# A change to a kernel

A Trainium2 kernel in raw Bass. Each change is traced through the code before it is run; then its result is given, and at the end why.

## The inputs

From the reference program:

~~~python
D_MODEL = 1024
BATCH = 1
SEQ = 1024
DEPTH = 1
CTX_LEN = 256
GRID_W = 64
CHUNK = 64
EPS = 1e-6
GLA_HEADS = 4
GLA_DK = 64
GLA_DV = 128
GLA_INNER = GLA_HEADS * GLA_DV
GLA_RANK = 16
GLA_GATE_NORM = 16.0
SSD_HEADS = 8
SSD_P = 64
SSD_N = 64
SSD_GROUPS = 2
SSD_INNER = SSD_HEADS * SSD_P
SSD_CONV_DIM = SSD_INNER + 2 * SSD_GROUPS * SSD_N
CONV_K = 3
D_MIX = GLA_INNER + SSD_INNER
D_FF = -(-8 * D_MODEL // (3 * 256)) * 256
PROJ_SIZES = (GLA_HEADS * GLA_DK, GLA_HEADS * GLA_DK, GLA_INNER, GLA_INNER, 2 * GLA_RANK,
              SSD_INNER, SSD_CONV_DIM, 2 * SSD_HEADS)
D_IN_PROJ = sum(PROJ_SIZES)
PROJ_SPLITS = tuple(int(s) for s in np.cumsum(PROJ_SIZES)[:-1])
DEPTH_2 = 2
N_META = 16
POOL_WIDTH = D_MODEL // 2
POOL_WINDOWS = (2, 4, 8, 16)
POOL_GROUPS = len(POOL_WINDOWS)
POOL_GROUP_DIM = POOL_WIDTH // POOL_GROUPS
N_HEADS = 8
QK_NOPE_DIM = 64
QK_ROPE_DIM = 32
QK_HEAD_DIM = QK_NOPE_DIM + QK_ROPE_DIM
V_HEAD_DIM = 64
MLA_WIDTH = N_HEADS * V_HEAD_DIM
def setup_inputs(seed=0):
    out = dict(first_inputs(seed))
    for name, value in second_inputs(seed + 1).items():
        if name != "x":
            out[name + "_2"] = value
    return out
def setup_inputs(seed=0):
    import zlib
    import numpy as np
    out = dict(_drawn_inputs(seed))
    spreads = {}
    factors = {'ctx': 2.94,
     'c_ctx': 4.583,
     'conv_b': 5.998,
     'gla_bg_f': 3.611,
     'gla_bg_b': 3.731,
     'meta_tokens_2': 6.7,
     'norm_gain_2': 8.0,
     'pool_scale_2': 8.0,
     'q_a_norm_gain_2': 8.0,
     'kv_a_norm_gain_2': 8.0,
     'w_q_b_2': 3.538,
     'q_norm_gain_2': 8.0,
     'k_norm_gain_2': 8.0}
    for name, (base, spread) in spreads.items():
        noise = np.random.default_rng([zlib.crc32(name.encode()), seed]).standard_normal(out[name].shape)
        drawn = base * np.exp(spread * noise) if base else spread * noise
        out[name] = __import__('jax').numpy.asarray(drawn.astype(out[name].dtype))
    for name, factor in factors.items():
        out[name] = (out[name] * factor).astype(out[name].dtype)
    return out
~~~

## The kernel

This version passes the check below. Parts that the changes do not touch are left out, as marked.

~~~python
import concourse.bass as bass
from concourse import mybir
from contextlib import ExitStack
ALU = mybir.AluOpType
ACT = mybir.ActivationFunctionType
AX = mybir.AxisListType
F32 = mybir.dt.float32
F32R = mybir.dt.float32r
BF16 = mybir.dt.bfloat16
I32 = mybir.dt.int32
NCTX, NLAT, NT = 256, 1024, 1280
NM = 16
# ... lines 13 to 67 left out
class Count:
    complete = False
    def __init__(self, sem):
        self.sem, self.n, self.at, self.said = sem, 0, {}, set()
    def up(self, *step, by=1):
        self.n += by
        if step:
            self.mark(*step)
        return self.sem, by
# ... lines 77 to 79 left out
        self.at[step] = self.n
    def __getitem__(self, step):
        step = step if isinstance(step, tuple) else (step,)
        return self.sem, self.at[step] if Count.complete else self.at.get(step, 1)
# ... lines 84 to 90 left out
        self.engine, self.ins = engine, ins
    def then_inc(self, sem, by):
        if self.ins is not None:
            self.ins.then_inc(sem, by)
        self.engine.last = (sem, self.engine.raised.get(sem.num, 0) + by)
        self.engine.raised[sem.num] = self.engine.last[1]
class Engine:
    def __init__(self, e=None):
        self.e, self.seen, self.raised, self.last = e, {}, {}, None
    def wait_ge(self, sem, v):
        if v > self.seen.get(sem.num, 0):
            self.seen[sem.num] = v
            if self.e is not None:
                self.e.wait_ge(sem, v)
# ... lines 105 to 108 left out
    def matmul(self, out, w, x, start, stop):
        return Issued(self, self.e and self.e.matmul(out, w, x, start=start, stop=stop, skip_group_check=True))
    def transpose(self, out, a, ident):
        return Issued(self, self.e and self.e.transpose(out, a, ident))
# ... lines 113 to 120 left out
    def copy(self, out, a):
        e = self.own()
        return Issued(self, e and e.copy(out, a))
# ... lines 124 to 126 left out
    def tensor_tensor(self, out, a, b, op):
        e = self.own()
        return Issued(self, e and e.tensor_tensor(out, a, b, op))
# ... lines 130 to 153 left out
    def dma_start(self, out, in_):
        return IssuedDma(self.e and self.e.dma_start(out, in_))
class IssuedDma:
    def __init__(self, ins):
        self.ins = ins
    def then_inc(self, sem, by):
        if self.ins is not None:
            self.ins.then_inc(sem, by)
class Banks:
    def __init__(self):
        self.of = {}
# ... lines 165 to 171 left out
    def take(self, key, count, *step, n=1, align=1, among=range(8)):
        ring = tuple(among)
        k = self.k.get(ring, 0) % len(ring)
        while k + n > len(ring) or k % align:
            k = (k + 1) % len(ring)
        self.k[ring] = k + n
        b = ring[k]
        self.of[key] = b
        free = [self.leave[b + i] for i in range(n) if self.leave[b + i] is not None]
        for i in range(n):
            self.leave[b + i] = (count, step)
        return b, [c[s] for c, s in free]
class Weights:
# ... lines 185 to 187 left out
        self.seq, self.half, self.by, self.last, self.count = [], [], {}, {}, 0
# ... lines 189 to 192 left out
    def take(self, key, name, i, raw, count, *step):
        u = self.u
        self.u += 1
        if u == len(self.seq):
            self.seq.append((name, i, raw))
            self.half.append(self.count)
            self.count += not raw
        assert self.seq[u] == (name, i, raw)
        self.last[key] = u
        self.by[u] = (count, step)
        return u
# ... lines 204 to 235 left out
def act_weights(e, W, upto):
    while W.hi_u <= min(upto, len(W.seq) - 1):
# ... lines 238 to 245 left out
        e.copy(W.halves(u)[0], W.staged(u)).then_inc(*W.hi.up(u))
# ... lines 247 to 261 left out
def pe_gemm(e, W, bank, psum, key, name, units, rhs, nch, N, done, count, M=128, among=range(8), each=False, cuts=None):
    bs = [bank.take((key, ci), count, key, ci, among=among) for ci in range(nch)]
    k0 = UNITS[name][units[0]][0]
    for n, i in enumerate(units):
# ... lines 266 to 270 left out
        for ka, kb in zip(cuts or (0, nk), (cuts or (0, nk))[1:]):
            for ci, (b, free) in enumerate(bs):
# ... lines 273 to 276 left out
                for k in range(ka, kb):
# ... lines 278 to 283 left out
                    if each and ci == nch - 1 and k < nk - 1:
                        ins.then_inc(*done.up("row", key, k))
# ... lines 286 to 302 left out
class Stage:
    def __init__(self, K, name):
        self.pe, self.act, self.dve, self.pool = (K.sig(f"{name}_{q}") for q in ("pe", "act", "dve", "pool"))
# ... lines 306 to 308 left out
def mixer(K):
    nc, I, W, bank, psum, C, R, P = K.nc, K.I, K.W, K.bank, K.psum, K.C, K.R, K.P
    mod, aff, idb, eps = K.mod, K.aff, K.idb, K.eps
    EPSC, ONEC = eps[:, 0:1], eps[:, 1:2]
    RS, ZS, YS = K.RS, K.ZS, K.YS
    smod, sproj, sssd, sgla = K.smod, K.sproj, K.sssd, K.sgla
# ... lines 315 to 317 left out
    with ExitStack() as fk:
        fk.enter_context(nc.sbuf_tensor("below_halves", [128, 23312], F32))
        hh = fk.enter_context(nc.sbuf_tensor("hh", [128, 8, 512], F32R))
        hl = fk.enter_context(nc.sbuf_tensor("hl", [128, 8, 512], F32R))
    with ExitStack() as fk:
        fk.enter_context(nc.sbuf_tensor("below_junk", [128, 14608], F32))
# ... lines 324 to 338 left out
    def at(off, *shape):
        return cut(mx, off, shape)
    def rb(r, kt, N):
        return r[:, None, :].broadcast_to([128, kt, N])
    cst1, row1 = at(0, 6, 128), at(768, ROW1)
    C.update({n: cst1[:, i, :] for i, n in enumerate(CONSTS[2:])})
    R.update({n: row1[:, a:b] for n, (a, b) in ROWS.items() if b <= ROW1})
# ... lines 346 to 351 stand in the diff
    xtk = at(13584, 10, 512)
    dA, dx, al, ecf = at(18704, 10, 16), at(18864, 160), at(19024, 16), at(19040, 10, 16)
    wsf, eto, et2 = at(19200, 10, 16), at(19360, 10, 16), at(19520, 10, 2, 4)
    SS, SG = at(19600, 2, 8, 256), at(36266, 2, 2, 8, 128)
    esc, tot = at(23696, 4, 10), at(23736, 4, 10)
    btk, xw, wga = at(27872, 10, 128), at(29152, 3, 512), mx[0:64, 31504:32016]
    rf, Eb, dtm = at(23776, 2, 8, 128), at(25824, 3, 8, 128), at(28896, 2, 8, 128)
    zt, ys, yb = at(30944, 3, 512), at(32480, 3, 512), at(34016, 2, 512)
    og, sm = at(35040, 2, 512), at(36064, 3, 4)
# ... lines 361 to 363 left out
    gtk = [at(o, 512) for o in (30688, 32016, 32528)] + [cut(stage, o, (512,)) for o in (0, 512)]
    for i_, n_ in enumerate(LEVELS):
        C[n_] = lvc[:, i_, :]
    att, ytk, sm4 = at(11048, 2, 2, 8, 128), at(15144, 2, 512), at(16168, 2, 8)
    with ExitStack() as fk:
        fk.enter_context(nc.sbuf_tensor("below_outputs", [128, 16640], F32))
        K.yhl = [[fk.enter_context(nc.sbuf_tensor(f"y{ch}_{n}", [128, 8, 512], F32R)) for n in ("hi", "lo")]
                 for ch in range(2)]
    dd, qe = at(28928, 2, 1024), at(30976, 2, 2, 512)
    qc = (at(24832, 2, 2, 512), at(33024, 2, 2, 512))
# ... lines 374 to 379 stand in the diff
    gin, gin2 = K.sig("gate_weights"), K.sig("levels_in")
    rd = [K.sig(f"r_in{i}") for i in range(4)]
    rd = [rd[i] for i in (0, 1, 0, 1, 0, 1, 2, 3)]
    K.yd = [K.sig(f"y_in{i}") for i in range(2)]
    def xp(m):
# ... lines 385 to 390 stand in the diff
            *cload.up("ctx", by=16))
        e.dma_start(cbuf[:, :], I["row"][:, c0:c0 + 1024].broadcast_to([128, 1024])).then_inc(*cload2.up("lat", by=16))
    def act_consts(e):
        cst = I["cst"].rearrange("p (a b) -> p a b", b=128)
        c0 = ROWS["c"][0]
        e.dma_start(K.cst[:, :, :], cst[:, 0:2, :]).then_inc(*consts.up(by=16))
        e.dma_start(K.par[:, :], I["par"]).then_inc(*consts.up(by=16))
        e.dma_start(cst1[:, :, :], cst[:, 2:len(CONSTS), :]).then_inc(*consts.up(by=16))
# ... lines 399 to 404 stand in the diff
        e.memset(eps[:, 1:2], 1.0).then_inc(*G.up("eps"))
        e.memset(xbc[:, :, :], 0.0).then_inc(*G.up())
        e.memset(xpx[:, :, :], 0.0).then_inc(*G.up())
        e.memset(xpc[:, :, :], 0.0).then_inc(*G.up())
        e.memset(ld[32:64, :], 1.0).then_inc(*G.up("zero"))
    def act_mod(e):
        A = smod.act
        act_consts(e)
        e.wait_ge(*cload["ctx"])
        e.activation(cbuf2[:, :], cbuf2[:, :], ACT.Silu).then_inc(*A.up("cc"))
# ... lines 415 to 420 stand in the diff
        e.wait_ge(*W.land[u % W.NS][u])
        if ctx:
            e.wait_ge(*smod.act["cc"])
            e.dot(junk[:, :], w, cbuf2[:, :], mod[:, 48 + m:49 + m]).then_inc(*D.up())
        e.wait_ge(*smod.act["c"])
        e.dot(junk[:, :], w, cbuf[:, :], mod[:, m:m + 1]).then_inc(*D.up("wm", m))
# ... lines 427 to 447 stand in the diff
    CONV_A = [(m, "a", part) for m in range(6) for part in range(3)]
    CONV_B = [(m, "b", part) for m in range(6) for part in range(3)]
    acc_a, acc_c = at(9000, 2, 448), at(9896, 2, 256)
    def proj_ticks(ch):
        plan = [[] for n in range(11 + 12)]
        if ch < 2:
            for i, s in enumerate(NORM):
                plan[i + (0 if ch else 2)].append(("norm", ch + 1, s))
        if ch == 1:
            for m in range(5):
                plan[3 + m].append(("conv", m, "c", 0))
            for i, c in enumerate(CONV_A):
                plan[6 + i * 14 // len(CONV_A)].append(("conv", *c))
        if ch == 2:
            for i, c in enumerate(CONV_B):
# ... lines 463 to 479 left out
    def take_rows(rows):
        for m in rows:
            W.take(("wm", m), "wm", m, True, K.late, "wm", m)
    def late_row(e, m):
        dve_mod_row(e, m, K.late, False)
    W.rows = late_row
    def pe_root(e, ch):
        N = chunks[ch][2]
        b, free = bank.take(("root", ch), sproj.act, "root", ch)
        for f in free:
            e.wait_ge(*f)
        e.wait_ge(*sproj.dve["sum", ch])
        e.matmul(psum[:, b, 0:N], C["ones"], tmp[:, 0, 0:N], True, True).then_inc(*sproj.pe.up("root", ch))
    def pe_steps(e, kk):
        T, A, D = sssd.pe, sssd.act, sssd.dve
# ... lines 495 to 503 left out
        if kk == 2:
# ... lines 505 to 508 left out
            for d in range(2):
                a_ = dA[:, :, d * 8:d * 8 + 8]
                e.matmul(psum[:, b, d * 80:d * 80 + 80], C["le" if d == 0 else "ge"], a_, True, True)
                e.matmul(psum[:, b, 160 + d * 80:240 + d * 80], C["gt" if d == 0 else "lt"], a_, True, True)
                ins = e.matmul(psum[:, b, 320 + d * 80:400 + d * 80], C["ones"], a_, True, True)
            ins.then_inc(*T.up("cums"))
    def act_steps(e, kk):
        T, A, D = sssd.pe, sssd.act, sssd.dve
# ... lines 517 to 532 left out
    def dve_steps(e, kk):
        T, A, D = sssd.pe, sssd.act, sssd.dve
# ... lines 535 to 546 left out
        if kk == 3:
            e.wait_ge(*A["eto"])
            e.tensor_tensor(wsf, wsf, dtk, ALU.mult).then_inc(*D.up())
            for d in range(2):
                e.tensor_copy(et2[0:64, :, d, :], eto[0:64, :, d * 8:d * 8 + 4]).then_inc(*D.up())
                e.tensor_copy(et2[64:128, :, d, :], eto[64:128, :, d * 8 + 4:d * 8 + 8]).then_inc(*D.up())
# ... lines 553 to 559 stand in the diff
                for s in tick():
                    if s == ("norm", ch + 1, "root"):
                        pe_root(e, ch + 1)
            def rhs(ci, k):
                return hh[:, k, 0:N], hl[:, k, 0:N], D["lo", ch, k]
            gemms = proj_gemms(ch)
            for n, key in enumerate(gemms):
# ... lines 567 to 569 left out
                beside()
            for half in range(3 if ch else 1):
                nt = N // 128
                bs = [bank.take(("tok", ch, half, t), A, "tok", ch, half, t) for t in range(nt)]
                for kk in range(4):
                    u = W.take(("tok", ch, half, kk), "wi", (14, 10, 18)[half] + kk, False, T, "unit", W.u)
# ... lines 576 to 578 left out
                    for t, (b, free) in enumerate(bs):
# ... lines 580 to 595 left out
                    beside()
# ... lines 597 to 607 left out
    def act_proj(e):
        T, D, A, G = sproj.pe, sproj.dve, sproj.act, sproj.pool
        def step(s):
            if s[0] == "conv":
                m, kind, part = s[1:]
                bias = P["convb"][:, m:m + 1]
# ... lines 614 to 629 left out
            elif what == "root":
                e.wait_ge(*T["root", ch])
                e.activation(rsd[:, 0:N], psum[:, bank.of["root", ch], 0:N], ACT.Sqrt, scale=1.0 / 1024,
                             bias=EPSC).then_inc(*A.up("root", ch))
            elif what[:3] == "aff":
                k = int(what[3])
                a, b = (aff[:, 0, :], mod[:, 0:8]) if ch else (aff[:, 1, :], mod[:, 48:56])
                e.wait_ge(*D["mul", ch, k // 4])
                for j in (k, k + 1):
# ... lines 639 to 644 stand in the diff
            step(("norm", 0, s))
        ring = 0
        def act_row(ch, k):
            N = chunks[ch][2]
# ... lines 649 to 651 left out
            e.copy(hh[:, k, 0:N], tmp[:, k, 0:N]).then_inc(*A.up("hi", ch, k))
        for ch, (src, s0, N, base) in enumerate(chunks):
# ... lines 654 to 656 left out
            for key in proj_gemms(ch):
# ... lines 658 to 661 left out
                if name == "wl":
                    e.copy(ld[0:48, base:base + N], ps[0:48]).then_inc(*A.up(key, 0))
                elif m < 6 and ch:
                    r0 = 1 + s0 // 64
                    dst = xp(m).rearrange("p (r c) -> p r c", c=66)[:, r0:r0 + 8, 1:65]
                    e.copy(dst, ps.rearrange("p (r c) -> p r c", c=64)).then_inc(*A.up(key, 0))
# ... lines 668 to 675 left out
            for half in range(3 if ch else 1):
# ... lines 677 to 686 left out
                for t in range(N // 128):
                    ps = psum[:, bank.of["tok", ch, half, t], :]
                    e.wait_ge(*T["tok", ch, half, t])
                    if half == 0:
                        e.copy(vt[:, base // 128 + t, :], ps).then_inc(*A.up("tok", ch, half, t))
# ... lines 692 to 698 left out
    def dve_proj(e):
        T, D, A = sproj.pe, sproj.dve, sproj.act
        def step(s):
            if s[0] == "conv":
                m, kind, part = s[1:]
                if kind == "c":
                    acc = acc_c[:, m % 2]
                    for dx_ in range(3):
                        v, wc = xpc[:, m, dx_:dx_ + 256], P["convw"][:, m * 9 + 3 + dx_:m * 9 + 4 + dx_]
# ... lines 708 to 719 left out
                for tap in range(part * 3, part * 3 + 3):
                    v = img[:, r0 + tap // 3:r1 + tap // 3, tap % 3:tap % 3 + 64]
                    wc = P["convw"][:, m * 9 + tap:m * 9 + tap + 1]
# ... lines 723 to 736 left out
            if what == "sum":
# ... lines 738 to 740 left out
                D.mark("sum", ch)
            elif what == "rec":
                e.wait_ge(*A["root", ch])
                e.reciprocal(rsd[:, 0:N], rsd[:, 0:N]).then_inc(*D.up("rec", ch))
            elif what[:3] == "mul":
                h = int(what[3])
                ks = slice(h * 4, h * 4 + 4)
# ... lines 748 to 754 stand in the diff
        dve_mod(e, beside)
        def dve_row(ch, k):
            N = chunks[ch][2]
            if ch:
# ... lines 759 to 762 left out
        for ch, (src, s0, N, base) in enumerate(chunks):
# ... lines 764 to 782 left out
    def pool_proj(e):
        T, D, A, G = sproj.pe, sproj.dve, sproj.act, sproj.pool
        ring = 0
        def load(ch):
            src, s0, N, base = chunks[ch]
            if ch:
                e.wait_ge(*D["mul", ch - 1, 1])
            e.dma_start(xin[:, :, 0:N], I[src].rearrange("(k p) t -> p k t", p=128)[:, :, s0:s0 + N]).then_inc(
                *xd.up(ch, by=16))
# ... lines 792 to 798 stand in the diff
                e.wait_ge(*D["mul", 2, 1])
                e.dma_start(wga, I["wga"]).then_inc(*gin.up("wga", by=16))
            if ch:
                for scratch in (RS, ZS):
                    for t in range(4):
# ... lines 804 to 823 left out
    def pe_gates(e, *tiles):
        T, D = sgla.pe, sgla.dve
        for t in tiles:
            k, free = bank.take(("g", t), D, "gtk", t, among=HIGH)
# ... lines 828 to 831 left out
    def pe_sums(e, *tiles):
        T, A, D = sgla.pe, sgla.act, sgla.dve
        for t in tiles:
            k, free = bank.take(("cum", t), A, "cum", t, among=HIGH if t < 5 else HIGH[2:])
# ... lines 836 to 843 left out
        b, free = bank.next(among)
# ... lines 845 to 848 left out
    def pe_ssd(e):
        T, A, D, G = sssd.pe, sssd.act, sssd.dve, sssd.pool
        e.wait_ge(*sproj.act["end"])
        def turn(t):
# ... lines 853 to 947 left out
        T, A, D = sgla.pe, sgla.act, sgla.dve
# ... lines 949 to 957 left out
        T, A = sgla.pe, sgla.act
# ... lines 959 to 963 left out
    def act_ssd(e):
        T, A, D, G = sssd.pe, sssd.act, sssd.dve, sssd.pool
        sproj.all_end(e)
        for t in TURNS:
            e.wait_ge(*T["xt", t])
            e.copy(xtk[:, t, :], psum[:, bank.of["xt", t], :]).then_inc(*A.up("xt", t))
# ... lines 970 to 973 left out
        for r in range(13):
# ... lines 975 to 979 left out
            if j < 8:
# ... lines 981 to 983 left out
                for h in range(8):
                    e.activation(dt1[:, h, :], C["ge"], ACT.Copy, scale=dtk[:, t, 8 + h:9 + h]).then_inc(*A.up())
# ... lines 986 to 1005 left out
            if 0 <= j < 8:
# ... lines 1007 to 1009 left out
                e.copy(og[:, j % 2], psum[:, bank.of["T", j], :]).then_inc(*A.up("og", j))
        A.mark("end")
    def dve_gates(e, b):
        T, A, D = sgla.pe, sgla.act, sgla.dve
# ... lines 1014 to 1021 left out
        T, A, D, G = sssd.pe, sssd.act, sssd.dve, sssd.pool
# ... lines 1023 to 1128 left out
    def pool_ssd(e):
        T, A, D, G = sssd.pe, sssd.act, sssd.dve, sssd.pool
        sproj.all_end(e)
        stored_rz(e)
        e.dma_start(lvc, I["cst"].rearrange("p (a b) -> p a b", b=128)[:, len(CONSTS):, :]).then_inc(
# ... lines 1134 to 1136 left out
        for r in range(12):
# ... lines 1138 to 1147 left out
            if j < 8:
                if j >= 2:
                    e.wait_ge(*D["E2", j - 2])
                e.tensor_tensor(dtm[:, j % 2], B8(C["le"]), HB(dtk[:, j + 2, 0:8], 128), ALU.mult).then_inc(*G.up())
# ... lines 1152 to 1160 left out
        D = sssd.dve
# ... lines 1162 to 1172 left out
        T, A, D = sgla.pe, sgla.act, sgla.dve
# ... lines 1174 to 1199 left out
        T, A, D = sgla.pe, sgla.act, sgla.dve
# ... lines 1201 to 1219 left out
        T, A, D = sgla.pe, sgla.act, sgla.dve
# ... lines 1221 to 1281 left out
        T, A, D, G = sgla.pe, sgla.act, sgla.dve, sgla.pool
        b, free = bank.take(("yo", j), D, "yo", j, n=2, align=2, among=(4, 5) if j < 4 else (4, 5, 6, 7))
# ... lines 1284 to 1298 left out
    def act_square(e, j):
        T, A, D = sgla.pe, sgla.act, sgla.dve
        e.wait_ge(*T["yo", j])
        if j >= 2:
            e.wait_ge(*T["turn", j - 2])
# ... lines 1304 to 1309 left out
        T, A, D = sgla.pe, sgla.act, sgla.dve
# ... lines 1311 to 1319 left out
    def pe_turn(e, j):
        T, A, D = sgla.pe, sgla.act, sgla.dve
        b, free = bank.take(("turn", j), D, "out", j, among=(6, 7) if j < 4 else (2, 3))
# ... lines 1323 to 1328 left out
        ins.then_inc(*T.up("turn", j))
# ... lines 1330 to 1332 left out
    def act_out(e, j):
        (hi, lo), y = out_halves(j)
        e.wait_ge(*sgla.pe["turn", j])
        e.activation(hi, y, ACT.Copy, scale=P["glan"]).then_inc(*sgla.act.up("out", j))
    def dve_out(e, j):
        (hi, lo), y = out_halves(j)
        e.wait_ge(*sgla.act["out", j])
        e.wait_ge(*sgla.pe["turn", j])
        e.scalar_tensor_tensor(lo, y, P["glan"], hi.bitcast(F32), ALU.mult, ALU.subtract).then_inc(*sgla.dve.up("out", j))
    K.outputs = {("pe", "product"): pe_yo, ("act", "product"): act_square, ("dve", "product"): dve_scale,
                 ("pe", "turn"): pe_turn, ("act", "turn"): act_out, ("dve", "turn"): dve_out}
    K.h_ssd = [Halves(("y", ch), sgla, K.yhl[ch][0][:, 4:8], K.yhl[ch][1][:, 4:8], K.ysf[ch],
                      lambda k, ch=ch: [(K.yd[ch], "in")], [(sssd.pe, ("T", 7))]) for ch in range(2)]
# ... lines 1346 to 1354 left out
        T, A, D, G = sgla.pe, sgla.act, sgla.dve, sgla.pool
# ... lines 1356 to 1388 left out
        T, A, D, G = sgla.pe, sgla.act, sgla.dve, sgla.pool
# ... lines 1390 to 1405 left out
    def act_gla(e):
        T, A, D, G = sgla.pe, sgla.act, sgla.dve, sgla.pool
        for s, n, r in with_outputs(act_round, e):
# ... lines 1409 to 1416 left out
            if s == 3 and whole(n):
                e.wait_ge(*T["lv", n])
                e.wait_ge(*D["lv", n // 8 * 8])
                for dst, src in quadrants(n):
                    e.copy(dst, src).then_inc(*A.up())
# ... lines 1422 to 1433 left out
    def dve_gla(e):
        T, A, D, G = sgla.pe, sgla.act, sgla.dve, sgla.pool
# ... lines 1436 to 1474 left out
        e.tensor_tensor(mod[:, 16:48], mod[:, 16:48], P["bmod"][:, 16:48], ALU.add).then_inc(*D.up())
        e.tensor_tensor(aff[:, 2, :], mod[:, 16:24], P["gpost"], ALU.mult).then_inc(*D.up())
        e.scalar_tensor_tensor(aff[:, 3, :], mod[:, 32:40], 1.0, P["fpre"], ALU.add, ALU.mult).then_inc(*D.up())
        e.tensor_tensor(aff[:, 4, :], mod[:, 40:48], P["fpost"], ALU.mult).then_inc(*D.up())
    def pool_gla(e):
        T, A, D, G = sgla.pe, sgla.act, sgla.dve, sgla.pool
# ... lines 1481 to 1497 left out
        D = sgla.dve
# ... lines 1499 to 1545 left out
    def __init__(self, key, st, x, N, A, dst, sq4, rs, ready, nch=1, have=False, kt=8, dim=1024, free=(),
                 late=(), by_two=None):
        self.by_two = by_two
        self.key, self.st, self.x, self.N, self.A, self.dst, self.sq4, self.rs = key, st, x, N, A, dst, sq4, rs
        self.ready, self.nch, self.have, self.kt, self.dim, self.free, self.late = ready, nch, have, kt, dim, free, late
# ... lines 1551 to 1561 left out
def pe_fill(e, bank, psum, C, n, among=range(8)):
    b, free = bank.next(among)
# ... lines 1564 to 1567 left out
def pe_norm(e, n, bank, psum, ones, C):
    T, A, D = n.st.pe, n.st.act, n.st.dve
    w = n.N // n.nch
    for c in range(n.nch):
        b, free = bank.take(("root", n.key, c), A, "root", n.key, c)
# ... lines 1573 to 1576 left out
        e.wait_ge(*D["sum", n.key])
        e.matmul(psum[:, b, 0:w], ones, n.sq4[:, 0, c * w:(c + 1) * w], True, True).then_inc(
            *T.up("root", n.key, c))
def act_norm(e, what, n, k, bank, psum, eps):
    T, A, D = n.st.pe, n.st.act, n.st.dve
# ... lines 1582 to 1588 left out
    if what == "root":
        w = n.N // n.nch
        for c in range(n.nch):
            e.wait_ge(*T["root", n.key, c])
            e.activation(n.rs[:, c * w:(c + 1) * w], psum[:, bank.of["root", n.key, c], 0:w], ACT.Sqrt,
                         scale=1.0 / n.dim, bias=eps).then_inc(*A.up("root", n.key, c))
def dve_norm(e, what, n, k):
    T, A, D = n.st.pe, n.st.act, n.st.dve
# ... lines 1597 to 1599 left out
    elif what == "root":
        e.wait_ge(*A["sq", n.key, n.kt // 2 - 1])
        e.tensor_tensor(n.sq4[:, 0], n.sq4[:, 0], n.sq4[:, 1], ALU.add).then_inc(*D.up("sum", n.key))
    elif what == "rec":
        for c in range(n.nch):
            e.wait_ge(*A["root", n.key, c])
        e.reciprocal(n.rs, n.rs).then_inc(*D.up("rec", n.key))
    elif what == "sc":
        for c, s in (*n.ready, *n.late):
            e.wait_ge(*c[s])
        if not n.have:
            e.wait_ge(*D["rec", n.key])
# ... lines 1612 to 1615 left out
    def __init__(self, key, st, hi, lo, src, ready, free, B=None):
        self.key, self.st, self.hi, self.lo, self.src, self.ready, self.B = key, st, hi, lo, src, ready, B
# ... lines 1618 to 1622 left out
def act_half(e, h, k):
    A = h.st.act
    for c, s in (*h.ready(k), *h.room(k)):
        e.wait_ge(*c[s])
    if h.B is None:
        e.copy(h.hi[:, k], h.src[:, k]).then_inc(*A.up("hi", h.key, k))
# ... lines 1629 to 1631 left out
    A, D = h.st.act, h.st.dve
# ... lines 1633 to 1650 left out
def blocks(K):
    nc, I, W, bank, psum, C, R, P = K.nc, K.I, K.W, K.bank, K.psum, K.C, K.R, K.P
    mod, aff, cosn, eps = K.mod, K.aff, K.cosn, K.eps
# ... lines 1654 to 1679 left out
    def y_half(ch, k):
        hi, lo = K.yhl[ch]
        ready = K.sgla.dve["out", 4 * ch + 3] if k < 4 else K.h_ssd[ch](k - 4)
        return hi[:, k], lo[:, k], ready
    def residual(key, st, ch, col, dst, sq4, ready, free, by_two=None):
        n = Norm((key, ch), st, yc[ch], 512, aff[:, col, :], yc[ch], sq4, rs2[:, 0:512], ready, free=free, by_two=by_two)
        return n, n.steps() + [("add", (key, ch, dst, n), k) for k in range(8)] + [("store", (key, ch), 0)]
# ... lines 1687 to 1773 left out
                e.tensor_tensor(dst[:, k], xc[:, k], yc[ch][:, k], ALU.add).then_inc(*D.up("add", (key, ch), k))
# ... lines 1775 to 1789 left out
    def pe_out(e, bs):
        for ch in range(2):
            for m in range(8):
                pe_gemm(e, W, bank, psum, ("wo", ch, m), "wo", [m], lambda ci, k: y_half(ch, k), 1, 512, sout.pe, sout.act,
                        among=range(8) if ch else (0, 1))
                bs.todo += OUT1[m] if ch else OUT0[m]
                bs.flush()
    def act_out(e, bs):
        T, A, D = sout.pe, sout.act, sout.dve
        for ch in range(2):
            for m in range(8):
# ... lines 1801 to 1803 left out
                e.copy(yc[ch][:, m], psum[:, bank.of[key, 0], :]).then_inc(*A.up(key, 0))
# ... lines 1805 to 1812 left out
    def pool_out(e, bs):
        e.wait_ge(*K.sgla.pe["turn", 7])
        e.dma_start(xc, XT[:, :, 0:512]).then_inc(*xld.up("x", 0, by=16))
        e.dma_start(XR[:, :, 0:NM], I["metaT"].rearrange("(k p) t -> p k t", p=128)).then_inc(
# ... lines 1817 to 1819 left out
    def dve_angles(e):
        D = sout.dve
# ... lines 1822 to 1825 left out
        e.tensor_tensor(pf, pf, P["padd"], ALU.add).then_inc(*D.up())
# ... lines 1827 to 1839 left out
    def pool_positions(e):
        e.wait_ge(*sout.pe["root", ("pre", 1), 0])
        pi_ = ar[:, 8 * U + 3200:8 * U + 3200 + NTB].bitcast(I32)
        e.dma_start(pi_, I["posT"]).then_inc(*posd.up("in", by=16))
    PARTS = ((0, 8), (8, 8), (16, 6))
    def pe_ffn(e, bs, ch, mid):
        T, A, D = sffn.pe, sffn.act, sffn.dve
# ... lines 1847 to 1864 left out
    def act_ffn(e, bs, ch, mid):
        T, A, D = sffn.pe, sffn.act, sffn.dve
        for part, (k0, nk) in enumerate(PARTS):
            for k in range(nk):
# ... lines 1869 to 1884 left out
                e.copy(uh[:, k], gg[:, k % 2, :]).then_inc(*A.up("uh", ch, m))
# ... lines 1886 to 1888 left out
            for m in range(8):
                key = ("wd", ch, part, m)
                act_weights(e, W, W.last[key] + 2)
                if part == 0:
                    e.wait_ge(*T[key, 0])
                    e.copy(yc[ch][:, m], psum[:, bank.of[key, 0], :]).then_inc(*A.up(key, 0))
                bs.tick(2 if part == 2 else 1)
    def dve_ffn(e, bs, ch, mid):
        T, A, D = sffn.pe, sffn.act, sffn.dve
# ... lines 1898 to 1976 left out
        free = NTB * 520
# ... lines 1978 to 1989 left out
        m.n0 = [(0, HT), (NM, NM + 512)][l]
# ... lines 1991 to 2035 left out
    def layer_load(e, n):
# ... lines 2037 to 2046 left out
        elif half == 0:
            e.wait_ge(*S.pe["s", HALF])
            e.dma_start(m.wg[0], XR[:, :, m.n0[0]:m.n0[0] + m.ht]).then_inc(*wld.up(*n, by=16))
        else:
            e.wait_ge(*S.pe["att", l])
            e.dma_start(m.wg[1], XR[:, :, m.n0[1]:m.n0[1] + m.ht]).then_inc(*wld.up(*n, by=16))
# ... lines 2053 to 2089 left out
        T, A, D = slay[l].pe, slay[l].act, slay[l].dve
# ... lines 2091 to 2103 left out
        b, free = bank.take(("krt", l), D, "krt")
# ... lines 2105 to 2111 left out
    def act_lay1(e, bs, l):
        T, A, D = slay[l].pe, slay[l].act, slay[l].dve
# ... lines 2114 to 2117 left out
        for half in range(2):
            def do(key, i):
                act_weights(e, W, min(W.last[key] + 2, W.last["kr", l, 1]))
                for ci in range(2):
# ... lines 2122 to 2124 left out
                    if key[0] == "u" and l == 0:
                        e.wait_ge(*sffn.pe["root", ("in", 0, 0), 1])
# ... lines 2127 to 2129 left out
                    e.copy(dst, psum[0:rows, bank.of[key, ci], 0:HC]).then_inc(*A.up(key, ci))
            rounds(l, half, e, bs, "act", do)
    def dve_lay1(e, bs, l):
        T, A, D = slay[l].pe, slay[l].act, slay[l].dve
# ... lines 2134 to 2162 left out
        D, G = S.dve, S.pool
# ... lines 2164 to 2191 left out
        T, A, D = S.pe, S.act, S.dve
# ... lines 2193 to 2205 left out
    def act_pg(e, l, groups):
        S, m = slay[l], M[l]
        T, A = S.pe, S.act
        for g in groups:
            for c, (c0, c1) in enumerate(PG_COLS):
                e.wait_ge(*T["pg", g, c])
                e.activation(m.upl[:, g, c0:c1], psum[:, bank.of["pg", l, g, c], 0:c1 - c0], ACT.Copy,
                             scale=P[f"ps_{l}"][:, g:g + 1]).then_inc(*A.up("pg", g, c))
    def pe_att(e, bs, l):
        S, m = slay[l], M[l]
        T, A, D, G = S.pe, S.act, S.dve, S.pool
        for s, t, r in stages(NTB, 2):
# ... lines 2218 to 2220 left out
            if s == 0:
# ... lines 2222 to 2242 left out
                if t == 0:
# ... lines 2244 to 2247 left out
                    e.transpose(psum[0:96, b, 0:128], m.grow, C["ident"]).then_inc(*T.up("gains"))
# ... lines 2249 to 2321 left out
    def act_att(e, bs, l):
        S, m = slay[l], M[l]
        T, A, D, G = S.pe, S.act, S.dve, S.pool
        e.wait_ge(*T["krt"])
        for half in range(2):
            e.wait_ge(*T["root", (f"kva_{l}", half), 1])
        for s, t, r in stages(NTB, 2):
            n, tk = rows_of(t), slice(t * 128, t * 128 + rows_of(t))
            X = m.qt[0:n, t % 2]
            if s == 0:
                if t >= 2:
                    e.wait_ge(*T["xT", t - 2, 3])
                for g in range(2):
                    kv = psum[0:n, bank.of["kv", l, t, g], :].rearrange("p (h x) -> p h x", x=128)
                    e.wait_ge(*T["kv", t, g])
                    e.copy(X[:, 8 + g * 4:12 + g * 4, 0:64], kv[:, :, 0:64]).then_inc(*A.up("kn", t, g))
# ... lines 2338 to 2350 left out
            else:
                if t == 0:
                    e.wait_ge(*D["gains"])
                for c in range(4):
                    e.wait_ge(*T["xT", t, c])
                    src = psum[0:96, bank.of["xT", l, t, c], :].rearrange("p (h x) -> p h x", x=128)[:, :, 0:n]
                    if c < 2:
                        e.copy(m.qT[:, c * 4:c * 4 + 4, tk], src).then_inc(*A.up("xT", t, c))
# ... lines 2359 to 2364 left out
        for s, it, r in stages(NI, 4):
# ... lines 2366 to 2369 left out
            if s == 0:
                b, nb = bank.of["s", l, it], (J + 511) // 512
                e.wait_ge(*D["max", it])
                if it >= 2:
                    e.wait_ge(*T["turned", it - 2])
# ... lines 2375 to 2380 left out
            elif s == 1:
# ... lines 2382 to 2385 left out
                if i == 8:
                    e.copy(m.pt[:, it % 3, 0:8 * n], psum[:, b, 0:8 * n]).then_inc(*A.up())
                    e.copy(m.pt[0:16, it % 3, 8 * n:9 * n], psum[0:16, b, 8 * n:9 * n]).then_inc(*A.up("pt", it, 0))
                else:
                    w = len(turns_of(i)[0]) * 128
                    e.copy(m.pt[:, it % 3, 0:w], psum[:, b, 0:w]).then_inc(*A.up("pt", it, 0))
            elif s == 3:
                for pr, c in turned_at(it):
# ... lines 2394 to 2396 left out
                    e.copy(m.oT[:, PAIRS[pr][0] // 2, c * 384:c * 384 + w], psum[:, bank.of["oT", l, pr, c], 0:w]).then_inc(
                        *A.up("oT", pr, c))
        bs.flush()
    def dve_att(e, bs, l):
        S, m = slay[l], M[l]
        T, A, D, G = S.pe, S.act, S.dve, S.pool
# ... lines 2403 to 2408 left out
        e.wait_ge(*T["root", (f"kva_{l}", 1), 1])
# ... lines 2410 to 2493 left out
    def pool_att(e, bs, l):
        S, m = slay[l], M[l]
        T, A, D, G = S.pe, S.act, S.dve, S.pool
# ... lines 2497 to 2503 left out
        e.dma_start(m.wkv_all, I[f"wkv_{l}"]).then_inc(*wkd.up(l, by=16))
        e.wait_ge(*T["in", l])
        for g in range(2):
            e.dma_start(m.wq[g], I[f"wq_{l}"][:, g * 2304:(g + 1) * 2304].rearrange("p (k n) -> p k n", k=6)).then_inc(
# ... lines 2508 to 2527 left out
        T, A, D = S.pe, S.act, S.dve
# ... lines 2529 to 2554 left out
    def act_lay2(e, bs, l, half):
        S, m = slay[l], M[l]
        T, A, D = S.pe, S.act, S.dve
# ... lines 2558 to 2563 left out
        for z, u0, o in ZG:
            for k in range(4):
# ... lines 2566 to 2573 left out
                for ci in range(m.nc):
                    cs = slice(ci * m.hc, (ci + 1) * m.hc)
                    e.wait_ge(*D["yg", l, half, z, k, ci])
                    e.copy(m.yh[:, o + k, cs], m.gb[:, (gn - m.nc + ci) % (2 * m.nc), :]).then_inc(*A.up("yh", l, half, z, k, ci))
# ... lines 2578 to 2604 left out
        T, A, D = S.pe, S.act, S.dve
# ... lines 2606 to 2662 left out
    def pool_lay2(e, bs, l, half):
        S, m = slay[l], M[l]
        T, A, D = S.pe, S.act, S.dve
        bs.todo += beside2(l, half)
        bs.flush()
        def load(k):
            if k < 4:
                e.wait_ge(*D[("up", l, half, 7, 1), m.nc - 1])
                if half and l == 0:
                    e.wait_ge(*T["root", ("next", 1, 0), 1])
# ... lines 2673 to 2678 left out
            e.dma_start(m.ring[:, k % 4, :], XR[:, k, m.n0[half]:m.n0[half] + m.ht]).then_inc(
# ... lines 2680 to 2683 left out
        for k in range(8):
            e.wait_ge(*D[("wo2", l, half, k), m.nc - 1])
            r = m.ring[:, k % 4, :]
            if l == 0:
                e.dma_start(XR[:, k, m.n0[half]:m.n0[half] + m.ht], r).then_inc(*rst[k % 4].up(l, half, k, by=16))
# ... lines 2689 to 2743 left out
def build(nc, I, OUT, stop=0):
    kind = "Internal"
    K = Common()
    K.nc, K.I, K.OUT = nc, I, OUT
    K.XR = nc.dram_tensor("xr_scratch", [128, 8, L2], F32, kind=kind).ap()
    K.RS = nc.dram_tensor("r_scratch", [128, 8, 512], F32, kind=kind).ap()
    K.ZS = nc.dram_tensor("z_scratch", [128, 8, 512], F32, kind=kind).ap()
    K.YS = nc.dram_tensor("y_scratch", [128, 8, NLAT], F32, kind=kind).ap()
    with ExitStack() as root:
        signals = []
        def sig(name):
            signals.append(Count(root.enter_context(nc.semaphore(name))))
            return signals[-1]
        K.sig = sig
        def sb(name, shape, dt=F32):
            return root.enter_context(nc.sbuf_tensor(name, shape, dt))
        K.psum = root.enter_context(nc.psum_tensor("psum", [128, 8, 512], F32))
        K.bank = Banks()
# ... lines 2762 to 2766 left out
        K.W = Weights(S, H, L, [sig(f"w_landed{i}") for i in range(Weights.NS)], sig("w_hi"), sig("w_lo"), I)
        K.cst = sb("cst", [128, 2, 128])
        K.C = {n: K.cst[:, i, :] for i, n in enumerate(CONSTS[0:2])}
        K.par = sb("par", [128, NPAR])
        K.row = sb("row", [128, ROWS["c"][0] - ROW1])
        K.P = {n: K.par[:, a:b] for n, (a, b) in PARS.items()}
        K.R = {n: K.row[:, a - ROW1:b - ROW1] for n, (a, b) in ROWS.items() if a >= ROW1 and n not in ("c", "cctx")}
# ... lines 2774 to 2915 left out
~~~

## The check

Each version is built for the chip and then run in the instruction-level simulator with its race detector on. The run must end, and the outputs must be finite and agree with the reference within bounds. A version can fail by a data race, a semaphore race, a deadlock, NaN or inf, wrong values, a read of memory that it has not written, or a refusal by the build. The simulator fills memory that was never written with NaN and refuses most reads of bytes that still belong to an earlier tile. The race detector takes semaphore waits and drains, with what follows from them, as order. Queue order serves between TensorE's matmuls and transposes, except in the row-tile case below; on another engine it does not order a compute instruction's write after an earlier compute instruction's read, whatever the distance. It also counts as data races, when nothing orders them, two engines on one PSUM bank and 32-partition quadrant, reads included; two matmuls from different row tiles of one tiling mode into one bank and quadrant; and two Pool instructions in which different Q7 cores both read or both write the same 16 partitions, the cores being counted from each operand's start partition. A wait on an engine's compute instruction covers its earlier compute instructions. Most reads of SBUF or PSUM bytes last written under another tensor's name are refused, padding included.

## Change 1, to the kernel above

~~~diff
--- before.py
+++ after.py
@@ -346,6 +346,7 @@
     kT, qT, vt = at(1320, 2, NT), at(3880, 2, NLAT), at(5928, 10, 512)
     cbuf2 = at(1320, 1024)
     cbuf = at(13584, 1024)
+    mrow, mturn, ccol = at(2344, 6, 1024), at(8488, 2, 1024), at(10536, 8, 2)
     xin, tmp, rsd, ev = at(15120, 8, 512), at(19216, 8, 512), at(31504, 512), at(32016, 2, 512)
     xpx, xpc, ld = at(33040, 4, 18 * 66), at(37792, 5, 258), mx[0:64, 39082:39082 + NT]
     xbc, dtk = at(11048, 2, 18 * 66), at(13424, 10, 16)
@@ -374,6 +375,7 @@
     K.ysf = (at(26880, 4, 512), at(1320, 4, 512))
     rt = [at((35072, 35584)[j % 2], 512) for j in range(6)] + [at(3368, 512), at(8488, 512)]
     consts, cload, cload2, xd = K.sig("consts"), K.sig("cload"), K.sig("cload2"), K.sig("x_in")
+    mwd = [K.sig(f"mod_rows_in{i}") for i in range(3)]
     evd = [K.sig(f"silu_out{i}") for i in range(2)]
     zd = [K.sig(f"z_in{i}") for i in range(3)]
     ogd = [K.sig(f"ossd_out{i}") for i in range(2)]
@@ -385,6 +387,7 @@
         return xpx[:, m, :] if m < 4 else xbc[:, m - 4, :]
     def xsrc(m, t):
         return xpc[:, m, t * 128:(t + 1) * 128] if t < 2 else xp(m)[:, (t - 2) * 128:(t - 1) * 128]
+    PE_ROWS = tuple(range(10, 16))
     def sp_mod(e):
         c0 = ROWS["c"][0]
         e.dma_start(cbuf2[:, :], I["row"][:, c0 + 1024:c0 + 2048].broadcast_to([128, 1024])).then_inc(
@@ -399,6 +402,10 @@
         e.dma_start(row1[:, :], I["row"][:, 0:ROW1].broadcast_to([128, ROW1])).then_inc(*consts.up(by=16))
         e.dma_start(K.row[:, :], I["row"][:, ROW1:c0].broadcast_to([128, c0 - ROW1])).then_inc(
             *consts.up("all", by=16))
+        for i in range(3):
+            a = (PE_ROWS[2 * i]) * 128 * 1024
+            e.dma_start(mrow[:, 2 * i:2 * i + 2, :], I["wm"][a:a + 2 * 128 * 1024].rearrange(
+                "(a p x) -> p a x", p=128, x=1024)).then_inc(*mwd[i].up("in", by=16))
     def pool_mod(e):
         G = smod.pool
         e.memset(eps[:, 0:1], 1e-6).then_inc(*G.up())
@@ -415,6 +422,37 @@
         e.wait_ge(*cload2["lat"])
         e.activation(cbuf[:, :], cbuf[:, :], ACT.Silu).then_inc(*A.up("c"))
         e.wait_ge(*smod.pool["eps"])
+        e.wait_ge(*smod.pe["cols"])
+        e.copy(ccol, psum[:, bank.of["ccol"], 0:32].rearrange("p (k s two) -> p k s two", s=2, two=2)[:, :, :, 0]).then_inc(
+            *A.up("ccol"))
+        act_turned(e, 0)
+        act_turned(e, 1)
+    def act_turned(e, i):
+        T, A = smod.pe, smod.act
+        e.wait_ge(*T["turn", i])
+        if i >= 2:
+            e.wait_ge(*T["row", i - 2])
+        b = bank.of["mrow", i]
+        e.copy(mturn[:, i % 2, :].rearrange("p (a x) -> p a x", a=2), psum[:, b:b + 2, :]).then_inc(*A.up("turned", i))
+    def pe_mod_turn(e, i):
+        T = smod.pe
+        b, free = bank.take(("mrow", i), smod.act, "turned", i, n=2, align=2, among=(2, 3, 6, 7))
+        for f in free:
+            e.wait_ge(*f)
+        e.wait_ge(*mwd[i // 2]["in"])
+        for k in range(8):
+            ins = e.transpose(psum[:, b + k // 4, k % 4 * 128:(k % 4 + 1) * 128], mrow[:, i, k * 128:(k + 1) * 128],
+                              C["ident"])
+        ins.then_inc(*T.up("turn", i))
+    def pe_mod_row(e, i):
+        T = smod.pe
+        if i == 0:
+            bank.take("mod", smod.dve, "mod_pe", among=(5,))
+        b = bank.of["mod"]
+        e.wait_ge(*smod.act["turned", i])
+        for k in range(8):
+            ins = e.matmul(psum[:, b, 2 * i:2 * i + 2], mturn[:, i % 2, k * 128:(k + 1) * 128], ccol[:, k, :], k == 0, k == 7)
+        ins.then_inc(*T.up("row", i))
     def dve_mod_row(e, m, D, ctx):
         u = W.last["wm", m]
         w = W.staged(u)
@@ -427,21 +465,43 @@
     def dve_mod(e, beside):
         D = smod.dve
         for m in range(16):
-            dve_mod_row(e, m, D, True)
-            beside(m)
+            if m not in PE_ROWS:
+                dve_mod_row(e, m, D, True)
+                beside(m)
         e.wait_ge(*consts["all"])
         e.tensor_copy(idb[:, 0, :], C["ident"]).then_inc(*D.up())
         e.tensor_copy(idb[:, 1, :], C["negS"]).then_inc(*D.up())
         e.tensor_copy(idb[:, 2, :], C["negT"]).then_inc(*D.up("idb"))
-        e.tensor_tensor(mod[:, 0:16], mod[:, 0:16], P["bmod"][:, 0:16], ALU.add).then_inc(*D.up())
-        e.tensor_tensor(mod[:, 48:64], mod[:, 48:64], P["bmod"][:, 0:16], ALU.add).then_inc(*D.up())
+        n0 = PE_ROWS[0]
+        e.tensor_tensor(mod[:, 0:n0], mod[:, 0:n0], P["bmod"][:, 0:n0], ALU.add).then_inc(*D.up())
+        e.tensor_tensor(mod[:, 48:48 + n0], mod[:, 48:48 + n0], P["bmod"][:, 0:n0], ALU.add).then_inc(*D.up())
+        e.wait_ge(*smod.pe["row", 5])
+        v = psum[:, bank.of["mod"], 0:12].rearrange("p (m s) -> p m s", s=2)
+        e.tensor_tensor(mod[:, n0:16], v[:, :, 0], P["bmod"][:, n0:16], ALU.add).then_inc(*D.up())
+        e.tensor_tensor(mod[:, 48 + n0:64], v[:, :, 1], P["bmod"][:, n0:16], ALU.add).then_inc(*D.up("mod_pe"))
         e.scalar_tensor_tensor(aff[:, 0, :], mod[:, 8:16], 1.0, P["gpre"], ALU.add, ALU.mult).then_inc(*D.up())
         e.scalar_tensor_tensor(aff[:, 1, :], mod[:, 56:64], 1.0, P["gpre"], ALU.add, ALU.mult).then_inc(
             *D.up("aff"))
     def pe_mod(e):
         e.wait_ge(*consts["all"])
-        for m in range(16):
+        for m in range(PE_ROWS[0]):
             W.take(("wm", m), "wm", m, True, smod.dve, "wm", m)
+        b, free = bank.take("ccol", smod.act, "ccol", among=(4,))
+        for s, (buf, ready) in enumerate(((cbuf, "c"), (cbuf2, "cc"))):
+            e.wait_ge(*smod.act[ready])
+            for k in range(8):
+                o = 4 * k + 2 * s
+                ins = e.matmul(psum[:, b, o:o + 2], buf[:, k * 128:(k + 1) * 128], C["ident"][:, 0:2], True, True)
+        ins.then_inc(*smod.pe.up("cols"))
+        for i in range(7):
+            if i < 6:
+                pe_mod_turn(e, i)
+            if i:
+                if i == 1:
+                    e.wait_ge(*smod.act["ccol"])
+                pe_mod_row(e, i - 1)
+            if i == 4:
+                pe_root(e, 0)
     chunks = (("ctxT", 0, 256, 0), ("xT", 0, 512, 256), ("xT", 512, 512, 768))
     NORM = ["load", "sum", "root", "rec", "mul0", "mul1", "aff0", "aff2", "aff4", "aff6"]
     ROWS_A, ROWS_B = (0, 7), (7, 16)
@@ -553,7 +613,6 @@
             D.mark("w")
     def pe_proj(e):
         T, D, A = sproj.pe, sproj.dve, sproj.act
-        pe_root(e, 0)
         for ch, (src, s0, N, base) in enumerate(chunks):
             tick = proj_ticks(ch)
             def beside():
@@ -639,6 +698,12 @@
                     e.activation(tmp[:, j, 0:N], tmp[:, j, 0:N], ACT.Identity, scale=a[:, j:j + 1],
                                  bias=b[:, j:j + 1]).then_inc(*A.up("aff", ch, j))
         for s in NORM:
+            if s == "root":
+                act_turned(e, 2)
+                act_turned(e, 3)
+            if s == "rec":
+                act_turned(e, 4)
+                act_turned(e, 5)
             if s == "aff0":
                 e.wait_ge(*smod.dve["aff"])
                 e.wait_ge(*smod.pool["zero"])
@@ -748,7 +813,7 @@
                 e.wait_ge(*D["rec", ch])
                 e.tensor_tensor(x[:, ks], xin[:, ks, 0:N], rb(rsd[:, 0:N], 4, N), ALU.mult).then_inc(
                     *D.up("mul", ch, h))
-        early = {7: ("sum",), 9: ("rec",), 10: ("mul0", "mul1")}
+        early = {4: ("sum",), 8: ("rec",), 9: ("mul0", "mul1")}
         def beside(m):
             for s in early.get(m, ()):
                 step(("norm", 0, s))
@@ -792,7 +857,7 @@
         load(0)
         for ch, (src, s0, N, base) in enumerate(chunks):
             if ch == 0:
-                e.wait_ge(*smod.dve["wm", 15])
+                e.wait_ge(*smod.dve["wm", PE_ROWS[0] - 1])
             if ch < 2:
                 load(ch + 1)
             else:
~~~

### Trace

1. Hunks in order.
- Views `mrow` (2344 to 8488), `mturn` (8488 to 10536) and `ccol` (10536 to 10552) on `mx`.
- Three semaphores `mwd`.
- `PE_ROWS` = 10..15.
- Three DMAs from `I["wm"]` on the ACT queue.
- ACT: `ccol` copy and `act_turned`. PE: `pe_mod_turn` and `pe_mod_row`, on banks 2, 3, 5, 6, 7.
- `dve_mod` skips rows 10..15 and reads PSUM bank 5.
- `pe_mod` takes ten rows, writes bank 4, and issues `pe_root(e, 0)`, which leaves `pe_proj`.
- ACT takes turned 2..5 around "root" and "rec".
- `early` moves to 4, 8, 9. Pool waits on `wm` 9.

2. Do the new views touch live bytes? `cbuf2` is 1320 to 2344 and ends where `mrow` starts. `kT`, `qT` and `vt` cover 1320 to 11048, so all three new views lie under them. `xbc`, zeroed by Pool, starts at 11048. `row1` starts at 768 and is followed by `kT` at 1320. `cbuf` is at 13584 and `xin` at 15120. During the modulation nothing printed shares these bytes.

3. Can ACT write `kT` or `vt` too early? Each `tok` copy comes after `e.wait_ge(*T["tok", ...])`, a PE instruction issued after every new transpose and row matmul, and that wait covers the earlier ones. The gemm copies follow their gemm in the same way, though their wait lines are left out. Before that ACT passes `e.wait_ge(*smod.dve["aff"])`. DVE reaches "aff" only after its own dots on `cbuf2` and after `row` 5. DVE's `acc_c` (9896) and `acc_a` (9000) overlie `mturn`, and DVE has already waited on `smod.pe["row", 5]`, which follows turned 5. All of those accesses are ordered.

4. The DMAs. For i = 0, 1, 2, a = 10, 12, 14 times 131072, and 2 * 131072 elements are read. The view `(a p x) -> p a x` gives [128, 2, 1024], the shape of `mrow[:, 2i:2i+2, :]`. The last one ends at row 16, below the late rows up to 48. Each has its own semaphore and PE waits on `mwd[i // 2]["in"]`, so the full 16 means landed. The layout of `I["wm"]` itself is set in lines left out.

5. The columns. PE waits on "c" and "cc". Then out[m, n] = sum over p of buf[p, 128k+m] * ident[p, n] = buf[n, 128k+m], and `buf` holds the same row on every partition. Both columns therefore equal element 128k+m of that row. The offset 4k+2s with k=7, s=1 gives 30:32, inside 0:32. The view `(k s two)` with two = 0 is [128, 8, 2], matching `ccol`. Everything read was written. Each matmul is a one-step group, so `start` clearing the bank's bits loses no data.

6. The transposes. With i=0, k=0..3 land in bank b and k=4..7 in b+1. `mrow[:, i, 128k:...]` is [output p, input x]; turned, it is [input, output], the stationary form. `act_turned` copies [128, 2, 512] into `mturn` seen as a=2, x=512, so block k is at 128k. The row matmul sums the eight k into columns 2i:2i+2 of bank 5. Does `k == 0` of row 1 spoil row 0? By the Trainium skill's PSUM page `first_mm` clears bits and not data, and row 0's group is closed by then. Its sum stays. The operands are fp32 on both sides and the output is fp32 in PSUM.

7. Banks. Ring (2,3,6,7), n=2: k=0 gives bank 2 and k=2 gives bank 6. At k=4 the modulo returns 0 and bank 2. So i=0,2,4 use 2,3 and i=1,3,5 use 6,7. The `free` of i=2 is turned 0; of i=5, turned 3. `pe_root(0)` uses the full ring, first trip, bank 0. The projection goes on at bank 1, then 2, 3 (freed by turned 4), 4 (by "ccol"), 5 (by "mod_pe"), 6, 7 (by turned 5). "mod_pe" is raised by the second DVE reader of bank 5. The ignored `free` lists of banks 4 and 5 are first uses. The ring counters' reset between build passes is in lines left out.

8. `mturn` reuse: turned 2 waits on `T["row", 0]`, turned 5 on row 3. ACT cannot overwrite a slot still being read. PE's read of `ccol` waits on "ccol" at i == 1.

9. Is there a cycle of waits? PE: cols, turn0, turn1, row0, turn2 (turned 0), row1, turn3 (turned 1), row2 (turned 2), turn4 (turned 2), row3 (turned 3), root (DVE sum), turn5 (turned 3), row4, row5. ACT: silu cc, silu c, ccol, turned0, turned1, squares, turned2, turned3, root, turned4, turned5, aff. Turned 3 needs turn3 and row1, both before PE's root. ACT's root needs PE's root, which needs the DVE sum after row 4; DVE's sum needs the squares, which ACT issues before turned2. DVE's "rec" after row 8 needs ACT's root. Turned 5 needs turn5, right behind PE's root. DVE's wait on row 5 comes after all ten rows and the muls, and nothing before row 5 needs DVE past "sum". Every chain ends.

10. The DVE adds. `v` is [128, 6, 2]; `v[:, :, 0]` (six latent values) goes to `mod[:, 10:16]`, and `v[:, :, 1]` to 58:64. s=0 is `cbuf`, used by `dve_mod_row` for `mod[:, m]`, and s=1 is `cbuf2`, for 48+m, so the assignment agrees. Each instruction has one PSUM input, and the other is in SBUF. The adds of 0:10 and 48:58 leave no gap. `idb` and `aff` keep their places.

11. Pool's wait on `wm` 15 must change, since that step is no longer marked; `wm` 9 is. Does load(1) then overwrite `xin` early? `load` also waits on `D["mul", 0, 1]`, raised in `beside(9)` after the last read of `xin`. That closes it.

12. Weight numbering: six fewer raw units shift every later u by six. `take` appends on its first pass and then compares, so the sequence follows. Slots go by `u % W.NS`, and `gtk` borrows `stage` offsets 0 and 512, which may depend on that shift. `NS` and the guards on those slots are left out, so no finding rests on them. Dependence on the order in which the engines' functions run (`bank.of["ccol"]`) is likewise unseen, though `dve_mod` already read `W.last` filled by PE.

13. Mixed counters: ACT raises `smod.act` between `sproj.act` steps. `Engine.last` holds the (semaphore, value) pair and `raised` is kept per semaphore, so values stay monotonic, each with one raising engine.

14. Weighing. No printed line gives a fault. The riskiest new access is ACT's and PE's use of `mturn` and banks 2, 3, 6, 7 across the stage border, closed by `e.wait_ge(*T["row", i - 2])` and by the `free` list of `take`. The remaining risk is the shifted slot numbering in unseen lines. The forecast is a pass.

Verdict before the run: it passes the check (chance of passing: 77 in 100).

### Result

The version passed the check.

## Why change 1 passed

A near version deadlocked:

~~~text
DeadlockException: Deadlock detected!
simulate(): machine quiescent with 5 timeline(s) still parked — deadlock:
  Core 0: ACT waits for PE, PE waits for ACT.
  Core 0: ACT is stuck at I-19650 (EventSemaphore, just before kernel.py:117): proj_pe (Sem110) is 0 and must be >= 1. PE I-152 (Matmult, kernel.py:110) would add 1, but comes 1 instruction after I-151, where PE is stuck; 136 more instructions would add to it.
  Core 0: PE is stuck at I-151 (EventSemaphore, just before kernel.py:110): mod_act (Sem107) is 7 and must be >= 8. ACT I-19654 (TensorCopy, kernel.py:123) would add 1, but comes 4 instructions after I-19650, where ACT is stuck; 1 more instruction would add to it.
[cut]
~~~

From that version to this one:

~~~diff
--- before.py
+++ after.py
@@ -437,5 +437,5 @@
     def pe_mod_turn(e, i):
         T = smod.pe
-        b, free = bank.take(("mrow", i), smod.act, "turned", i, n=2, align=2, among=(0, 1, 2, 3))
+        b, free = bank.take(("mrow", i), smod.act, "turned", i, n=2, align=2, among=(2, 3, 6, 7))
         for f in free:
             e.wait_ge(*f)
~~~

The easiest place to break is the shared bank ring around the first root matmul.

At `i == 4`, `pe_mod` calls `pe_mod_turn(e, 4)` and then `pe_root(e, 0)`. `pe_root` takes its bank from the full ring, whose first pick is bank 0, and it waits on whatever `leave` holds there. ACT issues `act_turned(e, 4)` only at `s == "rec"`, after the root activation. The root's bank must therefore not depend on turned 4.

`among=(2, 3, 6, 7)` ensures this: bank 0 has no earlier user, so the root waits for no turned copy.

With `among=(0, 1, 2, 3)`, turns 0, 2 and 4 use banks 0 and 1. Bank 0 then carries ("turned", 4). On `smod.act`, cc, c and ccol are 1 to 3 and turned 0 to 4 are 4 to 8. The message shows exactly this. PE is stuck at I-151 with `mod_act` at 7, needing 8. It stands just before matmul I-152, which would raise `proj_pe`. ACT waits for that at I-19650, with its eighth increment at I-19654 behind it. The "1 more instruction" is turned 5.

The rule comes from the code (`take` returns the last user's release) and from the message.

On a chip. No chip run of this version is shown, and a pass in the simulator leaves that open.

The trace in hindsight. The forecast was right. Steps 7 and 9 decided it. Step 7 puts the turns on 2, 3 and 6, 7 and the root on bank 0. Step 9 lists the waits in order and gives the root only the DVE sum, with turned 4 behind ACT's root.



Step 14 ranks `mturn` and the turned banks as the riskiest access and does not single out the root's bank, which is where the near version failed. Step 9's claim that the squares precede turned 2 rests on left-out lines, as do the layout of `I["wm"]` (step 4), the counter reset (step 7), and the slot shift and build order (step 12). The pass settles those doubts for the simulator only.

To carry over. When new work takes PSUM banks from a sub-ring of a shared allocator, compute which bank the next full-ring user gets and which release it inherits. Then check that the releasing engine does not issue that release behind a wait on that same user.
